# A change to a kernel

A Trainium2 kernel in raw Bass. Each change is traced through the code before it is run; then its result is given, and at the end why.

## The inputs

From the reference program:

~~~python
D_MODEL = 1024
BATCH = 1
SEQ = 1024
DEPTH = 1
DEC_BATCH = 1
DEC_SEQ = 256
PAST_LEN = 128
F32 = jnp.float32
HEAD_DIM = 64
MIX_WIDTH = D_MODEL
N_HEADS_A = MIX_WIDTH // (2 * HEAD_DIM)
WIDTH_A = N_HEADS_A * HEAD_DIM
N_HEADS_B = MIX_WIDTH // (2 * HEAD_DIM)
N_KV_B = N_HEADS_B // 4
WIDTH_B = N_HEADS_B * HEAD_DIM
KV_WIDTH_B = N_KV_B * HEAD_DIM
IN_COLS = 3 * WIDTH_A + WIDTH_B + 2 * KV_WIDTH_B
SPLITS = (WIDTH_A, 2 * WIDTH_A, 3 * WIDTH_A, 3 * WIDTH_A + WIDTH_B, 3 * WIDTH_A + WIDTH_B + KV_WIDTH_B)
DILATED_PATTERNS = ((128, 1), (512, 4), (2048, 16))
ROPE_THETA = 500000.0
ROPE_DIMS_A = HEAD_DIM // 4
AXIAL_THETA = 10000.0
GRID_W = 64
Q_BLOCK = 128
N_GROUPS = 4
EXPERTS_PER_GROUP = 8
N_EXPERTS = N_GROUPS * EXPERTS_PER_GROUP
TOP_K_IN_GROUP = 2
D_EXPERT = D_MODEL // 2
MOE_BLOCK = 128
EPS = 1e-6
NEG = -1e30
kernel_name = 'hybrid_dilated_axial_hmoe_encoder'
_drawn_inputs = setup_inputs
def setup_inputs(seed: int = 0) -> dict:
    key = jax.random.key(seed)
    ks = jax.random.split(key, 26)
    D = D_MODEL
    nrm = jax.random.normal
    return {
        'x_prompt': nrm(ks[0], (BATCH, SEQ, D), F32),
        'x_sample': nrm(ks[1], (DEC_BATCH, DEC_SEQ, D), F32),
        'c_prompt': nrm(ks[2], (BATCH, D), F32),
        'c_sample': nrm(ks[3], (DEC_BATCH, D), F32),
        'ln1_g': 1.0 + 0.05 * nrm(ks[4], (DEPTH, D), F32),
        'ln2_g': 1.0 + 0.05 * nrm(ks[5], (DEPTH, D), F32),
        'w_ada': 0.5 * D ** -0.5 * nrm(ks[6], (DEPTH, D, 6 * D), F32),
        'b_ada': 0.02 * nrm(ks[7], (DEPTH, 6 * D), F32),
        'w_in': D ** -0.5 * nrm(ks[8], (DEPTH, D, IN_COLS), F32),
        'w_out': MIX_WIDTH ** -0.5 * nrm(ks[9], (DEPTH, MIX_WIDTH, D), F32),
        'qn_g': 1.0 + 0.05 * nrm(ks[10], (DEPTH, HEAD_DIM), F32),
        'kn_g': 1.0 + 0.05 * nrm(ks[11], (DEPTH, HEAD_DIM), F32),
        'on_a_g': 1.0 + 0.05 * nrm(ks[12], (DEPTH, WIDTH_A), F32),
        'on_b_g': 1.0 + 0.05 * nrm(ks[13], (DEPTH, WIDTH_B), F32),
        'w_rg': D ** -0.5 * nrm(ks[14], (DEPTH, D, N_GROUPS), F32),
        'b_rg': 0.01 * nrm(ks[15], (DEPTH, N_GROUPS), F32),
        'w_re': D ** -0.5 * nrm(ks[16], (DEPTH, D, N_EXPERTS), F32),
        'b_re': 0.01 * nrm(ks[17], (DEPTH, N_EXPERTS), F32),
        'w1': D ** -0.5 * nrm(ks[18], (DEPTH, N_EXPERTS, D, D_EXPERT), F32),
        'w3': D ** -0.5 * nrm(ks[19], (DEPTH, N_EXPERTS, D, D_EXPERT), F32),
        'w2': D_EXPERT ** -0.5 * nrm(ks[20], (DEPTH, N_EXPERTS, D_EXPERT, D), F32),
        'lnf_g': 1.0 + 0.05 * nrm(ks[21], (D,), F32),
        'w_adaf': 0.5 * D ** -0.5 * nrm(ks[22], (D, 2 * D), F32),
        'b_adaf': 0.02 * nrm(ks[23], (2 * D,), F32),
    }
def setup_inputs(seed=0):
    import zlib
    import numpy as np
    out = dict(_drawn_inputs(seed))
    spreads = {}
    factors = {'ln1_g': 4.974,
     'ln2_g': 3.299,
     'qn_g': 8.0,
     'kn_g': 8.0,
     'on_a_g': 4.43,
     'on_b_g': 4.625,
     'b_rg': 37.895,
     'b_re': 8.0}
    for name, (base, spread) in spreads.items():
        noise = np.random.default_rng([zlib.crc32(name.encode()), seed]).standard_normal(out[name].shape)
        drawn = base * np.exp(spread * noise) if base else spread * noise
        out[name] = jnp.asarray(drawn.astype(out[name].dtype))
    for name, factor in factors.items():
        out[name] = (out[name] * factor).astype(out[name].dtype)
    return out
~~~

## The kernel

This version passes the check below. Parts that the changes do not touch are left out, as marked.

~~~python
from contextlib import ExitStack
import numpy as np
import concourse.bass as bass
from concourse import mybir
F32 = mybir.dt.float32
F32R = mybir.dt.float32r
BF16 = mybir.dt.bfloat16
I32 = mybir.dt.int32
ALU = mybir.AluOpType
ACT = mybir.ActivationFunctionType
AX = mybir.AxisListType
P = 128
D = 1024
KC = D // P
S0, S1 = 1024, 256
T = S0 + S1
NT = T // P
NT0 = S0 // P
HD = 64
NHA = NHB = 8
NKVB = 2
NKH = NHA + NKVB
WA = NHA * HD
IN_COLS = 3 * WA + WA + 2 * NKVB * HD
EPS = 1e-6
NG, EPG, NE, FE = 4, 8, 32, 512
HALF = 512
SCALE = HD ** -0.5
VW = HD + 1
BW = HD + 2
VA = NHA * VW
WIN = 256
NOV = (2 * T) // P - 1
NBLK = NE + NOV
NRAW, NEXTRA = 12, 8
BLOCKS = [(0, 512), (512, 1024), (1024, 1536), (1536, 2048), (2048, 2304)]
class Steps:
    def __init__(self, eng, sem):
        self.eng, self.sem, self.base, self.n = eng, sem, 0, 0
# ... lines 40 to 50 left out
class Memory:
# ... lines 52 to 58 left out
    def sb(self, name, shape, dt=F32):
        return self.ctx.enter_context(self.nc.sbuf_tensor(f"{self.prefix}_{name}", shape, dt))
    def ps(self, name, shape=(P, 512), dt=F32):
        return self.ctx.enter_context(self.nc.psum_tensor(f"{self.prefix}_{name}", list(shape), dt))
    def sem(self, name):
        self.owned.append(self.nc.alloc_semaphore(f"{self.prefix}_{name}"))
        return self.owned[-1]
# ... lines 66 to 72 left out
def stage_modulation(nc, w_hi, w_lo, cT, first, x_all, c_all, w_ada, b_ada, ln1_g, w_in, rope_tab, qn_g, kn_g, mods):
    NR = 10
    WHALF = IN_COLS // 2
    NV, NC, NWC = 2, 2 * KC, 2 * KC
    with ExitStack() as ctx:
# ... lines 78 to 80 left out
        ident = m.sb("ident", [2, 2])
# ... lines 82 to 131 left out
        def _(dve):
# ... lines 133 to 144 left out
            for n in range(NWC):
                k, half = divmod(n, 2)
                cols = slice(half * WHALF, (half + 1) * WHALF)
# ... lines 148 to 179 left out
def stage_projection(nc, w_hi, w_lo, cT, first, x_all, mods, rope_tab, w_ada, b_ada, w_adaf, b_adaf, ln2_g, lnf_g, q_dram, k_dram, v_dram):
    CW, KS, NR = 256, 4, 2
    with ExitStack() as ctx:
# ... lines 183 to 190 left out
        ident = m.sb("ident", [P, P])
# ... lines 192 to 205 left out
        PLACE = (slice(0, 512), slice(512, 1024), None, slice(1024, 1536), slice(1536, 1792))
        vectors = [(w_ada, b_ada, v * D, {4: ln2_g}.get(v)) for v in range(2, 6)] + [(w_adaf, b_adaf, 0, None), (w_adaf, b_adaf, D, lnf_g)]
        PARTS = [(v, part) for v in range(len(vectors)) for part in range(D // CW)]
# ... lines 209 to 213 left out
        PLACES = [(t, n) for t in range(NT) for n in ((3, 4, 0, 1, 2) if t == LAST else (0, 1, 2, 3, 4))]
        PLACE_OF = {place: g for g, place in enumerate(PLACES)}
# ... lines 216 to 227 left out
        def _(sp):
# ... lines 229 to 232 left out
            def load_ring(i):
                part, c = divmod(i, KC // KS)
# ... lines 235 to 240 left out
            def load_bias(i):
                v, part = PARTS[i]
                _, b, c0, norm = vectors[v]
                cols = slice(c0 + part * CW, c0 + (part + 1) * CW)
# ... lines 245 to 251 left out
            def store_row(i):
                v, part = PARTS[i]
# ... lines 254 to 262 left out
            def body(t, b, u, s_next, last):
# ... lines 264 to 270 left out
                for n in order(last):
# ... lines 272 to 284 left out
                    dst, c, w = stores[n]
# ... lines 286 to 289 left out
                    rows = values[:].rearrange("p h d -> p (h d)") if n == 2 else stage[:, PLACE[n]]
# ... lines 291 to 321 left out
        def _(act):
# ... lines 323 to 333 left out
            def body(t, b, u, s_next, last):
                if not last:
                    square(t + 1, 1 - b, u + b)
                for n in order(last):
                    lo, hi = BLOCKS[n]
# ... lines 339 to 435 left out
        def _(pe):
# ... lines 437 to 443 left out
            def modulate(i):
                if i >= NSLOT:
                    return
                part, c = divmod(i, KC // KS)
                pe.wait_ge(ring_loaded[i % NR], 16 * (i // NR + 1))
                if part >= 2 and c == 0:
                    pe.wait_ge(group_added, KS * (part - 1))
# ... lines 451 to 458 left out
            def body(t, b, u, s_next, last):
                pe.wait_ge(hT_ready, t + 1)
                for n in order(last):
                    lo, hi = BLOCKS[n]
                    if PLACE_OF[t, n] >= 4:
                        t0, n0 = PLACES[PLACE_OF[t, n] - 4]
                        pe.wait_ge(bank_read[n0], t0 + 2)
# ... lines 466 to 477 left out
class Ahead:
    def __init__(self, m):
        self.raw, self.ident = m.sb("raw", [P, NRAW, D]), m.sb("ident", [P, P])
        self.gain = m.sb("gain", [P, KC])
        self.raw_loaded, self.w_loaded = m.sems("raw_loaded", NRAW), m.sems("w_loaded", KC)
        self.o_loaded, self.x_loaded, self.gain_loaded = m.sems("o_loaded", 2), m.sems("x_loaded", 2), m.sem("gain_loaded")
    def load_weights(self, sp, w_out, on_a_g, on_b_g, x_all):
        half = P // 2
        sp.dma_start(self.gain[0:half, :], on_a_g.rearrange("(p k) -> p k", k=KC)).then_inc(self.gain_loaded, 16)
        sp.dma_start(self.gain[half:P, :], on_b_g.rearrange("(p k) -> p k", k=KC)).then_inc(self.gain_loaded, 16)
        for k in range(KC):
            sp.dma_start(self.raw[:, k, :], w_out.rearrange("(p k) n -> p k n", k=KC)[:, k, :]).then_inc(self.w_loaded[k], 16)
        for t in range(2):
            sp.dma_start(self.raw[:, KC + 2 + t, :], x_all[t * P:(t + 1) * P, :]).then_inc(self.x_loaded[t], 16)
    def load_o(self, sp, o_dram):
        for t in range(2):
            sp.dma_start(self.raw[:, KC + t, :], o_dram[t * P:(t + 1) * P, :]).then_inc(self.o_loaded[t], 16)
def stage_dilated(nc, ahead, kT_b, kL_b, v2_b, parts_b, qT_b, ident_f, ident, fold, q_dram, k_dram, v_dram, count_tab, branches, y_dram):
    near_dram, far_dram = branches
    HP, STEPS = NHA // 2, NT0 + 1
    LAST = NHA * STEPS
    PAD = 64
    KW = PAD + S0 + PAD + S1
    SAMPLE = PAD + S0 + PAD
# ... lines 502 to 514 stand in the diff
        sc = [m.ps(f"sc{i}") for i in range(2)]
# ... lines 516 to 526 stand in the diff
        def turns(i):
# ... lines 528 to 533 stand in the diff
            return range(i, i + 1) if i < 7 else range(2 * i - 7, 2 * i - 5)
# ... lines 535 to 543 stand in the diff
            sp.wait_ge(pads_made, 5)
            sp.dma_start(v_near[64:P, 0].rearrange("p h d -> p (h d)"), va[0:64, :]).then_inc(v_loaded, 16)
            sp.dma_start(v_near[:, 1:NT0].rearrange("p t h d -> p t (h d)"), va[64:S0 - 64, :].rearrange("(t p) n -> p t n", p=P)
                         ).then_inc(v_loaded, 16)
            sp.dma_start(v_near[0:64, NT0].rearrange("p h d -> p (h d)"), va[S0 - 64:S0, :]).then_inc(v_loaded, 16)
            for g in range(2):
                sp.dma_start(v_far[:, 4 * g:4 * g + 4].rearrange("p c h d -> p c (h d)"),
# ... lines 551 to 570 stand in the diff
                    sp.dma_start(far_dram[g * 512:(g + 1) * 512, h, :].rearrange("(p c) d -> p c d", c=4),
                                 ob[:, b, 4 * g:4 * g + 4, 1, :]).then_inc(stored[b], 16)
                sp.dma_start(near_dram[0:S0, h, :].rearrange("(t p) d -> p t d", p=P), ob[:, b, 0:NT0, 0, :]).then_inc(stored[b], 16)
# ... lines 574 to 580 stand in the diff
            pool.memset(v_near[:, 0], 0.0).then_inc(pads_made, 1)
# ... lines 582 to 588 stand in the diff
                pool.wait_ge(q_hi, h + 1)
                pool.tensor_tensor(parts_q[:, h % 2, :, 1, :], q[:, :, cols], parts_q[:, h % 2, :, 0, :].bitcast(F32), ALU.subtract
                                   ).then_inc(q_lo, 1)
            for kv in range(NKVB):
                pool.wait_ge(b_hi, 2 * kv + 1)
                pool.tensor_tensor(parts_k[:, kv, :, 2, :], k[:, :, kv * HD:(kv + 1) * HD], parts_k[:, kv, :, 0, :].bitcast(F32), ALU.subtract
                                   ).then_inc(b_lo, 1)
                if kv == 0:
                    pool.wait_ge(b_hi, 2)
                    pool.tensor_tensor(parts_b[:, :, 1, :].rearrange("p (t a) d -> p t a d", a=2), q[:, 0:4, P:2 * P].rearrange("p t (a d) -> p t a d", d=HD),
                                       parts_b[:, :, 0, :].rearrange("p (t a) d -> p t a d", a=2).bitcast(F32), ALU.subtract).then_inc(b_lo, 1)
            pool.wait_ge(b_hi, 4)
            for kv in range(NKVB):
                step = pool.tensor_tensor(v2_b[:, :, kv, 1, :], q[:, :, kv * HD:(kv + 1) * HD], v2_b[:, :, kv, 0, :].bitcast(F32),
                                          ALU.subtract)
            step.then_inc(b_lo, 1)
# ... lines 605 to 611 stand in the diff
                for c in range(2):
                    step = act.copy(parts_k[:, h % 2, :, c, :], k[:, :, cols])
                step.then_inc(k_hi, 1)
                act.wait_ge(q_loaded[h // 2], 16)
                act.copy(parts_q[:, h % 2, :, 0, :], q[:, :, cols]).then_inc(q_hi, 1)
            def split_hi_b(kv):
                act.wait_ge(kv_loaded, 32)
                act.wait_ge(turned, NGR * (NHA - 1 + kv))
                for c in range(2):
                    step = act.copy(parts_k[:, kv, :, c, :], k[:, :, kv * HD:(kv + 1) * HD])
                step.then_inc(b_hi, 1)
                if kv == 0:
                    act.wait_ge(qb_loaded, 16)
                    act.copy(parts_b[:, :, 0, :].rearrange("p (t a) d -> p t a d", a=2), q[:, 0:4, P:2 * P].rearrange("p t (a d) -> p t a d", d=HD)).then_inc(b_hi, 1)
                    return
                for i in range(NKVB):
                    step = act.copy(v2_b[:, :, i, 0, :], q[:, :, i * HD:(i + 1) * HD])
                step.then_inc(b_hi, 1)
            def keep_turned(h, i):
                n = NGR * h + i
                what, t0, w = turns(i)
                act.wait_ge(turned, n + 1)
                if i == 0 and h >= 2:
                    act.wait_ge(scores_ready, STEPS * (h - 1))
                if what == 2:
# ... lines 637 to 642 stand in the diff
                    act.copy(kL[:, h % 2, c:c + w * P], gp[n % 2][:, 0:w * P]).then_inc(turn_kept, 1)
            def keep_turned_b(i):
                n = NGR * NHA + i
                kv, what, t0 = TURNS_B[i]
                act.wait_ge(turned, n + 1)
                if what == "q":
                    act.copy(qT_b[:].rearrange("p h t -> p (h t)"), gp[n % 2][:]).then_inc(turn_kept, 1)
                    return
                dst = kT_b if what == "k" else kL_b
                if kv is None:
                    act.copy(dst[:, :, S0:T], gp[n % 2][:].rearrange("p (k t) -> p k t", k=NKVB)).then_inc(turn_kept, 1)
                else:
                    act.copy(dst[:, kv, t0 * P:(t0 + 4) * P], gp[n % 2][:]).then_inc(turn_kept, 1)
            def exp(n):
                h, i = divmod(n, STEPS)
                act.wait_ge(masked, n + 1)
                if n >= 2:
                    act.wait_ge(tp_ready, n - 1)
                for x in range(2):
                    step = act.activation(prob[:, n % 2, x, :], s[:, n % 2, x, :], ACT.Exp, bias=ob[:, h % 2, i, x, HD + 1:BW], scale=-1.0)
                step.then_inc(exped, 1)
            act.wait_ge(zeros_made, 1)
            act.activation(warm[:], zeros[:, 0:1], ACT.Exp)
            split_hi(0)
            act.wait_ge(pads_made, 5)
# ... lines 668 to 689 left out
        def _(dve):
            dve.wait_ge(id_made, 2)
            dve.tensor_copy(ident[:], ident_f[:]).then_inc(id_ready, 1)
            dve.tensor_tensor(fold[:], ident_f[:, 0:HD], ident_f[:, HD:P], ALU.add).then_inc(id_ready, 1)
            dve.memset(parts_k[:, :, :, 3, :].bitcast(F32), 0.0).then_inc(pads_made, 1)
            for z in (kT, kL):
                dve.memset(z[:, :, 0:PAD].bitcast(F32), 0.0)
                dve.memset(z[:, :, PAD + S0:SAMPLE].bitcast(F32), 0.0).then_inc(pads_made, 1)
            def mask(n):
                h, i = divmod(n, STEPS)
                if n == 0:
                    dve.wait_ge(counts_loaded, 16)
                if i == 0 and h >= 2:
                    dve.wait_ge(stored[h % 2], 64 * (h // 2))
                dve.wait_ge(scores_ready, n + 1)
                if n >= 2:
                    dve.wait_ge(exped, n - 1)
                for x in range(2):
                    if i == NT0:
                        table = 5 + x
                    elif x == 0:
                        table = 0 if i == 0 else 2 if i == NT0 - 1 else 1
                    else:
                        table = 3 + i // 4
                    step = dve.tensor_tensor_reduce(s[:, n % 2, x, :], sc[n % 2][:, x * WIN:(x + 1) * WIN], counts[:, table, :], -SCALE, 3e38,
                                                    ALU.add, ALU.min, ob[:, h % 2, i, x, HD + 1:BW])
                step.then_inc(masked, 1)
            def keep_pT(n):
                dve.wait_ge(tp_ready, n + 1)
                if n >= 2:
                    dve.wait_ge(pv_ready, n - 1)
                dve.tensor_copy(pT[:, n % 2].rearrange("p c t -> p (c t)"), tp[n % 2][:]).then_inc(pT_kept, 1)
            def keep_o(g):
                h, j = divmod(g, 3)
# ... lines 724 to 729 stand in the diff
                if n + 2 < LAST:
                    mask(n + 2)
                keep_pT(n)
                if n >= 3 and n % 3 == 1:
                    keep_o(n // 3 - 1)
            keep_o(LAST // 3 - 1)
        @block.tensor
        def _(pe):
# ... lines 738 to 746 stand in the diff
                    elif what == 0:
                        src = parts_k[:, h % 2, t0 + t, 0:2].rearrange("p a d -> p (a d)")
                    else:
                        src = parts_k[:, h % 2, t0 + t, 2:4].rearrange("p a d -> p (a d)")
                    mm = pe.transpose(gp[n % 2][:, t * P:(t + 1) * P].bitcast(F32R), src, ident[:])
                mm.then_inc(turned, 1)
            def turn_b(i):
                n = NGR * NHA + i
                kv, what, t0 = TURNS_B[i]
                pe.wait_ge(b_lo, 2 if what == "q" else 1 if kv == 0 else 3)
                pe.wait_ge(turn_kept, n - 1)
                for j in range(4):
                    of, t = (j // 2, NT0 + j % 2) if kv is None else (kv, t0 + j)
                    if what == "q":
                        src = parts_b[:, j].rearrange("p a d -> p (a d)")
                    elif what == "k":
                        src = parts_k[:, of, t, 0:2].rearrange("p a d -> p (a d)")
                    else:
                        src = parts_k[:, of, t, 2:4].rearrange("p a d -> p (a d)")
                    mm = pe.transpose(gp[n % 2][:, j * P:(j + 1) * P].bitcast(F32R), src, ident[:])
                mm.then_inc(turned, 1)
            def scores(n):
                h, i = divmod(n, STEPS)
# ... lines 770 to 788 stand in the diff
                if n >= 2:
                    pe.wait_ge(pT_kept, n - 1)
                for j in range(4):
                    mm = pe.transpose(tp[n % 2][:, j * P:(j + 1) * P], prob[:, n % 2, j // 2, (j % 2) * P:(j % 2 + 1) * P], ident_f[:])
                mm.then_inc(tp_ready, 1)
            def values(n):
                h, i = divmod(n, STEPS)
                g = n // 3
                pe.wait_ge(pT_kept, n + 1)
                if n == 0:
                    pe.wait_ge(v_loaded, 16 * 6)
                if n % 3 == 0 and g >= 2:
                    pe.wait_ge(o_kept, g - 1)
# ... lines 802 to 811 left out
                mm.then_inc(pv_ready, 1)
            pe.wait_ge(id_ready, 2)
            pe.wait_ge(pads_made, 5)
# ... lines 815 to 818 left out
            for n in range(LAST):
# ... lines 820 to 822 left out
                p_transposes(n)
                if h + 1 < NHA:
                    for j in turns_at(i):
                        turn(h + 1, j)
                else:
                    for j in turns_b_at(i):
                        turn_b(j)
# ... lines 830 to 838 stand in the diff
    STEPS = [(u, hh) for u, (t, _) in enumerate(UNITS) for hh in (range(G) if MAIN[t] else (None,))]
    LAST, NU = len(STEPS), len(UNITS)
    FIRST_OF = {u: min(n for n, (w, _) in enumerate(STEPS) if w == u) for u in range(NU)}
    END_OF = {u: max(n for n, (w, _) in enumerate(STEPS) if w == u) + 1 for u in range(NU)}
    def chunks(u):
        return (NT0, 0) if MAIN[UNITS[u][0]] else (2, NT0)
    def before(t):
        return sum(MAIN[:t])
    def branch_loads(t):
        return sum(32 if MAIN[i] else 16 for i in range(t % 2, t + 1, 2))
    with ExitStack() as ctx:
        m = Memory(nc, ctx, "gqa")
        q = m.sb("q", [P, 2, WA])
        parts, qT = (parts0, m.sb("parts", [P, NHB, 2, HD], F32R)), (qT0, m.sb("qT", [P, G, P], F32R))
        s, prob = m.sb("s", [P, 2, S0]), m.sb("prob", [P, 2, S0])
        p_hi, p_lo = m.sb("p_hi", [P, 2, NT0, G, P], F32R), m.sb("p_lo", [P, 2, NT0, G, P], F32R)
        oT = m.sb("oT", [P, 2, G, P])
        neg_max, den, rden = m.sb("neg_max", [P, 2, G]), m.sb("den", [P, 4, G]), m.sb("rden", [P, 2, G])
        o = m.sb("o", [P, 2, 2, WA])
# ... lines 858 to 863 stand in the diff
        tp = [m.ps(f"tp{i}") for i in range(2)]
        ot, gp = m.ps("ot"), m.ps("gp")
        names = ("consts", "mso_ready", "rso_ready", "normed", "q_hi", "q_lo", "used", "qT_kept", "scores_ready", "masked", "exped",
                 "pv_ready", "oT_kept", "rden_ready", "o_ready", "gapped", "weighted", "summed", "rsum_ready", "merged", "lowest")
        (consts, mso_ready, rso_ready, normed, q_hi, q_lo, used, qT_kept, scores_ready, masked, exped, pv_ready, oT_kept, rden_ready,
         o_ready, gapped, weighted, summed, rsum_ready, merged, lowest) = (m.sem(n) for n in names)
        tp_ready, hi_kept, lo_kept = m.sems("tp_ready", 2), m.sems("hi_kept", 2), m.sems("lo_kept", 2)
        q_loaded, stored, joined, parts_loaded = (m.sems("q_loaded", 2), m.sems("stored", 2), m.sems("joined", 2),
# ... lines 872 to 882 left out
        def halves(dst, u, hh, half):
# ... lines 884 to 886 left out
            return (dst[:, u % 2, 0:2, 2 * half:2 * half + 2, :], tp[half][:].rearrange("p (h c t) -> p c h t", h=2, t=P))
        @block.sync
        def _(sp):
            def load_q(t):
                sp.dma_start(q[:, t % 2, :], q_dram[TILES[t] * P:(TILES[t] + 1) * P, WA:2 * WA]).then_inc(q_loaded[t % 2], 16)
            def load_branches(t):
                rows = slice(TILES[t] * P, (TILES[t] + 1) * P)
                sp.dma_start(near[:, t % 2], near_dram[rows]).then_inc(parts_loaded[t % 2], 16)
                if MAIN[t]:
                    sp.dma_start(far[:, t % 2], far_dram[rows]).then_inc(parts_loaded[t % 2], 16)
            load_q(1)
            load_branches(0)
# ... lines 899 to 904 stand in the diff
                        sp.wait_ge(stored[b], 16)
                    ahead.load_o(sp, o_dram)
                if t + 1 < NT:
                    if t >= 1:
                        sp.wait_ge(merged, t)
                    load_branches(t + 1)
                sp.wait_ge(normed, 2 * t + 1)
                sp.dma_start(o_dram[TILES[t] * P:(TILES[t] + 1) * P, 0:WA], o[:, t % 2, 0, :]).then_inc(joined[t % 2], 16)
                if t + 3 < NT:
                    sp.wait_ge(q_lo, t + 1)
                    load_q(t + 3)
                sp.wait_ge(normed, 2 * t + 2)
                sp.dma_start(o_dram[TILES[t] * P:(TILES[t] + 1) * P, WA:2 * WA], o[:, t % 2, 1, :]).then_inc(stored[t % 2], 16)
# ... lines 918 to 927 stand in the diff
                if t >= 2:
                    pool.wait_ge(used, TURN["q", 2 * (t - 2) + 1] + 1)
                pool.tensor_copy(parts[t % 2][:, :, 0, :], v).then_inc(q_hi, 1)
                pool.wait_ge(q_hi, t)
                pool.tensor_tensor(parts[t % 2][:, :, 1, :], v, parts[t % 2][:, :, 0, :].bitcast(F32), ALU.subtract).then_inc(q_lo, 1)
            def join(t):
                b = t % 2
                pool.wait_ge(weighted, before(t) + 1)
                pool.tensor_tensor(near[:, b, :, 0:VW], near[:, b, :, 0:VW], weight[:, 0, :].unsqueeze(2).to_broadcast([P, NHA, VW]), ALU.mult)
                pool.tensor_tensor(far[:, b, :, 0:VW], far[:, b, :, 0:VW], weight[:, 1, :].unsqueeze(2).to_broadcast([P, NHA, VW]), ALU.mult
                                   ).then_inc(summed, 1)
                pool.wait_ge(summed, 2 * before(t) + 1)
                pool.tensor_tensor(near[:, b, :, 0:VW], near[:, b, :, 0:VW], far[:, b, :, 0:VW], ALU.add).then_inc(summed, 1)
            def divide(t):
# ... lines 942 to 945 left out
                pool.tensor_tensor(o[:, b, 0, :].rearrange("p (h d) -> p h d", d=HD), near[:, b, :, 0:HD],
                                   rsum[:].unsqueeze(2).to_broadcast([P, NHA, HD]), ALU.mult).then_inc(merged, 1)
# ... lines 948 to 967 left out
        def _(act):
            def exp(n):
                u, hh = STEPS[n]
                act.wait_ge(masked, n + 1)
                if n >= 2:
                    act.wait_ge(tp_ready[1], n - 1)
                if hh is not None:
                    act.activation(prob[:, n % 2, :], s[:, n % 2, :], ACT.Exp, bias=neg_max[:, u % 2, hh:hh + 1], scale=-1.0,
                                   accum_out=den[:, u % 4, hh:hh + 1]).then_inc(exped, 1)
# ... lines 977 to 1018 left out
        def _(dve):
# ... lines 1020 to 1031 left out
            def keep_lo(n):
                u, hh = STEPS[n]
                for half in range(2):
                    dve.wait_ge(hi_kept[half], n + 1)
                    lo, src = halves(p_lo, u, hh, half)
                    hi, _ = halves(p_hi, u, hh, half)
# ... lines 1038 to 1110 left out
        def _(pe):
# ... lines 1112 to 1138 left out
            def values(u, part, of):
# ... lines 1140 to 1146 left out
                lo, hi = part * n_ch // of, (part + 1) * n_ch // of
# ... lines 1148 to 1191 left out
def stage_output(nc, ahead, w1, w3, logits, o_dram, x_all, mods, w_rg, b_rg, w_re, b_re,
                 x1, h2_dram):
    NL = NG + NE
    with ExitStack() as ctx:
        m = Memory(nc, ctx, "out")
        w_hi, w_lo = m.sb("w_hi", [P, KC, D], F32R), m.sb("w_lo", [P, KC, D], F32R)
        ring, ring_loaded, gain, ident = ahead.raw, ahead.raw_loaded, ahead.gain, ahead.ident
# ... lines 1199 to 1272 left out
        def _(act):
            act.wait_ge(gain_loaded, 32)
            act.sem_inc(h2_stored, 16)
            def weights_hi(i):
                c, k = divmod(i, KC)
                cols = slice(c * HALF, (c + 1) * HALF)
# ... lines 1279 to 1305 left out
        def _(dve):
            dve.sem_inc(logits_kept, 1)
            def weights_lo(i):
                c, k = divmod(i, KC)
                cols = slice(c * HALF, (c + 1) * HALF)
# ... lines 1311 to 1396 left out
def stage_route(nc, extra, extra_loaded, w2, w3, logits, gates, slots, tokens, overflow):
# ... lines 1398 to 1400 left out
    with ExitStack() as ctx:
# ... lines 1402 to 1412 left out
        v1, v2, v3 = (m.sb(n, [P, NT]) for n in ("v1", "v2", "v3"))
# ... lines 1414 to 1419 left out
        before = m.sb("before", [P, NT + 1, NE], BF16)
# ... lines 1421 to 1428 left out
        own_sem, consts, subbed, exped, d_ready, e_ready, sel_ready, pos_ready, places_ready, tokens_ready = (
# ... lines 1430 to 1451 left out
        def _(sp):
            for n in range(NEXTRA):
                w, k = (w2[0], FE // P) if n < NEXTRA // 2 else (w3[1], KC)
                rows = slice(n, n + 1) if n < NEXTRA // 2 else slice(2 * n - NEXTRA, 2 * n - NEXTRA + 2)
# ... lines 1456 to 1565 left out
def stage_experts(nc, raw, raw_loaded, extra, extra_loaded, tokens, h2_dram, w1, w3, w2, y_dram):
    FC = FE // P
    CH, NSPL = D, 6
    with ExitStack() as ctx:
        m = Memory(nc, ctx, "exp")
        w_hi, w_lo = m.sb("w_hi", [P, NSPL, CH], F32R), m.sb("w_lo", [P, NSPL, CH], F32R)
        rows = m.sb("rows", [P, 2], I32)
# ... lines 1573 to 1577 left out
        ident = m.sb("ident", [P, P])
        pa, pb, thp = m.ps("pa"), m.ps("pb"), m.ps("thp")
        py, txp = m.ps("py", (P, D)), m.ps("txp", (P, D))
# ... lines 1581 to 1624 left out
        def _(sp):
            def body(e, b=None, turn=None):
                for c in chunks(e):
# ... lines 1628 to 1630 left out
                    dst, loaded, _ = raw_at(e, c)
# ... lines 1632 to 1811 left out
def stage_overflow(nc, tokens, overflow, h2_dram, w1, w3, w2, y_dram):
    FC = FE // P
    with ExitStack() as ctx:
        m = Memory(nc, ctx, "ovf")
        w1_sb, w3_sb, w2_sb = m.sb("w1", [P, KC, FE]), m.sb("w3", [P, KC, FE]), m.sb("w2", [P, FC, D])
        rows = m.sb("rows", [P, 1], I32)
        xg, xT = m.sb("xg", [P, D]), m.sb("xT", [P, KC, P])
        u, hm, hT, y = m.sb("u", [P, FE]), m.sb("hm", [P, FE]), m.sb("hT", [P, FC, P]), m.sb("y", [P, D])
        ident = m.sb("ident", [P, P])
        pa, pb, thp = m.ps("pa"), m.ps("pb"), m.ps("thp")
        py, txp = m.ps("py", (P, D)), m.ps("txp", (P, D))
# ... lines 1823 to 1905 left out
def stage_combine(nc, raw, gates, slots, x1, y_dram, mods, out):
    NY, NM, AHEAD = 3, 3, 4
    with ExitStack() as ctx:
# ... lines 1909 to 1913 left out
        rows = m.sb("rows", [P, NT, 2], I32)
        ident, gate = m.sb("ident", [P, P]), m.sb("gate", [P, NT, 2, P])
        mix = [m.ps(f"mix{i}", (P, D)) for i in range(NM)]
        names = ("eps_made", "id_made", "rows_ready", "gate_ready", "mixed", "gated", "x2_ready", "ms_ready", "rstd_ready", "scaled", "res_ready")
        (eps_made, id_made, rows_ready, gate_ready, mixed, gated, x2_ready, ms_ready, rstd_ready, scaled, res_ready) = (m.sem(n) for n in names)
# ... lines 1919 to 2016 left out
def hybrid_encoder_kernel(nc, x_all, c_all, ln1_g, ln2_g, w_ada, b_ada, w_in, w_out, qn_g, kn_g, on_a_g, on_b_g,
# ... lines 2018 to 2022 left out
    branches = scratch("near", (T, NHA, BW)), scratch("far", (S0, NHA, BW))
    o, h2 = scratch("o", (T, D)), scratch("h2", (T, D))
    y = scratch("y", (NBLK * P, D))
    with ExitStack() as ctx:
# ... lines 2027 to 2029 left out
        stage_modulation(nc, w_hi, w_lo, cT, first, x_all, c_all, w_ada, b_ada, ln1_g, w_in, rope_tab, qn_g, kn_g, mods)
        stage_projection(nc, w_hi, w_lo, cT, first, x_all, mods, rope_tab, w_ada, b_ada, w_adaf, b_adaf, ln2_g, lnf_g, q, k, v)
    late = ExitStack()
    ahead = Ahead(Memory(nc, late, "ahead"))
    with ExitStack() as ctx:
        m = Memory(nc, ctx, "kv")
        kT, kL, v2 = m.sb("kT", [P, NKVB, T], F32R), m.sb("kL", [P, NKVB, T], F32R), m.sb("v2", [P, NT, NKVB, 2, HD], F32R)
# ... lines 2037 to 2043 stand in the diff
        logits, gates = m.sb("logits", [P, NT, NG + NE]), m.sb("gates", [P, 2, NT])
        slots, tokens = m.sb("slots", [P, 2, NT], I32), m.sb("tokens", [P, NBLK], I32)
        overflow = m.sb("overflow", [1, NOV + 1], I32)
        with ExitStack() as ring_ctx:
            raw, raw_loaded = ahead.raw, ahead.raw_loaded
            stage_output(nc, ahead, w1, w3, logits, o, x_all, mods, w_rg, b_rg, w_re, b_re,
                         x1, h2)
# ... lines 2051 to 2053 left out
            stage_experts(nc, raw, raw_loaded, extra, extra_loaded, tokens, h2, w1, w3, w2, y)
# ... lines 2055 to 2063 left out
    for S in (S0, S1):
# ... lines 2065 to 2103 left out
~~~

## The check

Each version is built for the chip and then run in the instruction-level simulator with its race detector on. The run must end, and the outputs must be finite and agree with the reference within bounds. A version can fail by a data race, a semaphore race, a deadlock, NaN or inf, wrong values, a read of memory that it has not written, or a refusal by the build. The simulator fills memory that was never written with NaN and refuses most reads of bytes that still belong to an earlier tile.

## Change 1, to the kernel above

~~~diff
--- before.py
+++ after.py
@@ -502,13 +502,16 @@
     NGR = STEPS
     with ExitStack() as ctx:
         m = Memory(nc, ctx, "dil")
-        rows = ahead.raw[:].rearrange("p s d -> p (s d)")
-        q, k = (rows[:, i * NT * WA:(i + 1) * NT * WA].rearrange("p (t n) -> p t n", n=WA) for i in range(2))
+        flat = ahead.raw[:].rearrange("p s d -> p (s d)")
+        sizes = (NT * 2 * P, NT * 2 * P, 7 * WIN, WIN, (NT0 + 1) * VA)
+        q, k, counts, zeros, v_near = (flat[:, sum(sizes[:i]):sum(sizes[:i + 1])] for i in range(len(sizes)))
+        q, k = (z.rearrange("p (t n) -> p t n", n=2 * P) for z in (q, k))
+        counts, v_near = counts.rearrange("p (n w) -> p n w", w=WIN), v_near.rearrange("p (t h d) -> p t h d", h=NHA, d=VW)
+        far_k, far_l = m.sb("far_k", [P, 2, 4, WIN], F32R), m.sb("far_l", [P, 2, 4, WIN], F32R)
         parts_k = m.sb("parts_k", [P, 2, NT, 4, HD], F32R)
         parts_q = m.sb("parts_q", [P, 2, NT, 2, HD], F32R)
         qT, kT, kL = m.sb("qT", [P, 2, T], F32R), m.sb("kT", [P, 2, KW], F32R), m.sb("kL", [P, 2, KW], F32R)
-        v_near, v_far, v_sam = m.sb("v_near", [P, NT0 + 1, NHA, VW]), m.sb("v_far", [P, NT0, NHA, VW]), m.sb("v_sam", [P, 2, NHA, VW])
-        counts, zeros = rows[:, 2 * NT * WA:2 * NT * WA + 7 * WIN].rearrange("p (n w) -> p n w", w=WIN), rows[:, 2 * NT * WA + 7 * WIN:]
+        v_far, v_sam = m.sb("v_far", [P, NT0, NHA, VW]), m.sb("v_sam", [P, 2, NHA, VW])
         s, prob, pT = m.sb("s", [P, 2, 2, WIN]), m.sb("prob", [P, 2, 2, WIN]), m.sb("pT", [P, 2, 4, P])
         ob = m.sb("ob", [P, 2, STEPS, 2, BW])
         warm = m.sb("warm", [P, 1])
@@ -516,11 +519,11 @@
         tp = [m.ps(f"tp{i}") for i in range(2)]
         op = [m.ps(f"op{i}") for i in range(2)]
         gp = [m.ps(f"gp{i}") for i in range(2)]
-        names = ("id_made", "id_ready", "zeros_made", "pads_made", "zeros_stored", "counts_loaded", "v_loaded", "kv_loaded",
+        names = ("id_made", "id_ready", "zeros_made", "pads_made", "counts_loaded", "v_loaded", "kv_loaded",
                  "qb_loaded", "k_hi", "q_hi", "k_lo", "q_lo", "b_hi", "b_lo", "turned", "turn_kept", "scores_ready", "masked",
-                 "exped", "tp_ready", "pT_kept", "pv_ready", "o_kept")
-        (id_made, id_ready, zeros_made, pads_made, zeros_stored, counts_loaded, v_loaded, kv_loaded, qb_loaded, k_hi, q_hi,
-         k_lo, q_lo, b_hi, b_lo, turned, turn_kept, scores_ready, masked, exped, tp_ready, pT_kept, pv_ready, o_kept
+                 "exped", "tp_ready", "pT_kept", "pv_ready", "o_kept", "far_kept")
+        (id_made, id_ready, zeros_made, pads_made, counts_loaded, v_loaded, kv_loaded, qb_loaded, k_hi, q_hi,
+         k_lo, q_lo, b_hi, b_lo, turned, turn_kept, scores_ready, masked, exped, tp_ready, pT_kept, pv_ready, o_kept, far_kept
          ) = (m.sem(n) for n in names)
         q_loaded, k_loaded, stored = m.sems("q_loaded", HP), m.sems("k_loaded", HP), m.sems("stored", 2)
         block = ctx.enter_context(nc.Block())
@@ -528,6 +531,11 @@
             return i // 3, 4 * (i % 3), min(4, NT - 4 * (i % 3))
         TURNS_B = [(0, "k", 0), (0, "k", 4), (0, "low", 0), (0, "low", 4), (0, "q", 0), (1, "k", 0), (1, "k", 4), (1, "low", 0),
                    (1, "low", 4), (None, "k", NT0), (None, "low", NT0)]
+        FIRST_FAR = (0, 1, 3, 4)
+        def far_copy(h, i):
+            what, t0, w = turns(i)
+            dst = (far_k, far_l)[what][:, h % 2, :, t0 * P // 4:(t0 + w) * P // 4]
+            return dst, gp[(NGR * h + i) % 2][:, 0:w * P].rearrange("p (m c) -> p c m", c=4)
         def turns_at(i):
             return range((3 * i + 1) // 2, (3 * i + 4) // 2) if i < 6 else ()
         def turns_b_at(i):
@@ -535,9 +543,12 @@
         @block.sync
         def _(sp):
             def load_heads(hp):
-                cols = slice(hp * P, (hp + 1) * P)
-                sp.dma_start(k[:, :, cols], k_dram[:, cols].rearrange("(t p) n -> p t n", p=P)).then_inc(k_loaded[hp], 16)
-                sp.dma_start(q[:, :, cols], q_dram[:, cols].rearrange("(t p) n -> p t n", p=P)).then_inc(q_loaded[hp], 16)
+                cols, at = slice(hp * P, (hp + 1) * P), slice(hp % 2 * P, (hp % 2 + 1) * P)
+                if hp >= 2:
+                    sp.wait_ge(k_lo, 2 * hp - 2)
+                    sp.wait_ge(q_lo, 2 * hp - 2)
+                sp.dma_start(k[:, :, at], k_dram[:, cols].rearrange("(t p) n -> p t n", p=P)).then_inc(k_loaded[hp], 16)
+                sp.dma_start(q[:, :, at], q_dram[:, cols].rearrange("(t p) n -> p t n", p=P)).then_inc(q_loaded[hp], 16)
             load_heads(0)
             sp.dma_start(counts.rearrange("p n w -> p (n w)"), count_tab).then_inc(counts_loaded, 16)
             va = v_dram[:, 0:VA]
@@ -551,20 +562,18 @@
                              va[g * 512:(g + 1) * 512, :].rearrange("(p c) n -> p c n", c=4)).then_inc(v_loaded, 16)
             sp.dma_start(v_sam[:].rearrange("p t h d -> p t (h d)"), va[S0:T, :].rearrange("(t p) n -> p t n", p=P)
                          ).then_inc(v_loaded, 16)
-            for hp in range(1, HP):
-                load_heads(hp)
-            sp.wait_ge(zeros_made, 1)
-            sp.dma_start(y_dram[NE * P:NBLK * P, :].rearrange("(p b) (r d) -> p (b r) d", p=P, d=WIN),
-                         zeros[:].unsqueeze(1).to_broadcast([P, NOV * D // WIN, WIN])).then_inc(zeros_stored, 16)
+            load_heads(1)
             for h in range(NHA):
                 b = h % 2
-                if h == 2:
-                    sp.wait_ge(k_lo, 2)
+                if h in (1, 3):
+                    load_heads(2 + h // 2)
+                if h == 4:
+                    sp.wait_ge(k_lo, 6)
                     sp.dma_start(k[:, :, 0:P], k_dram[:, WA:WA + P].rearrange("(t p) n -> p t n", p=P)).then_inc(kv_loaded, 16)
-                    sp.wait_ge(q_lo, 2)
+                    sp.wait_ge(q_lo, 6)
                     sp.dma_start(q[:, :, 0:P], v_dram[:, VA:VA + P].rearrange("(t p) n -> p t n", p=P)).then_inc(kv_loaded, 16)
-                if h == 4:
-                    sp.wait_ge(q_lo, 4)
+                if h == 6:
+                    sp.wait_ge(q_lo, 8)
                     sp.dma_start(q[:, 0:4, P:2 * P], q_dram[0:P, WA:2 * WA].rearrange("p (t n) -> p t n", n=P)).then_inc(qb_loaded, 16)
                 for g in range(2):
                     sp.wait_ge(o_kept, 3 * h + 2 + g)
@@ -574,7 +583,6 @@
                 sp.dma_start(near_dram[S0:T, h, :].rearrange("(t p) d -> p t d", p=P), ob[:, b, NT0, :, :]).then_inc(stored[b], 16)
             for b in range(2):
                 sp.wait_ge(stored[b], 64 * (NHA // 2))
-            sp.wait_ge(zeros_stored, 16)
         @block.gpsimd
         def _(pool):
             make_identity(nc, pool, ident_f, id_made)
@@ -582,7 +590,7 @@
             pool.memset(v_near[:, NT0], 0.0).then_inc(pads_made, 1)
             pool.memset(zeros[:], 0.0).then_inc(zeros_made, 1)
             for h in range(NHA):
-                cols = slice(h * HD, (h + 1) * HD)
+                cols = slice(h % 4 * HD, (h % 4 + 1) * HD)
                 pool.wait_ge(k_hi, h + 1)
                 pool.tensor_tensor(parts_k[:, h % 2, :, 2, :], k[:, :, cols], parts_k[:, h % 2, :, 0, :].bitcast(F32), ALU.subtract
                                    ).then_inc(k_lo, 1)
@@ -605,7 +613,7 @@
         @block.scalar
         def _(act):
             def split_hi(h):
-                cols = slice(h * HD, (h + 1) * HD)
+                cols = slice(h % 4 * HD, (h % 4 + 1) * HD)
                 act.wait_ge(k_loaded[h // 2], 16)
                 if h >= 2:
                     act.wait_ge(turned, NGR * (h - 1))
@@ -637,6 +645,8 @@
                     act.copy(qT[:, h % 2, t0 * P:(t0 + w) * P], gp[n % 2][:, 0:w * P]).then_inc(turn_kept, 1)
                     return
                 c = SAMPLE if t0 == NT0 else PAD + t0 * P
+                if h and t0 < NT0:
+                    act.copy(*far_copy(h, i))
                 if what == 0:
                     act.copy(kT[:, h % 2, c:c + w * P], gp[n % 2][:, 0:w * P]).then_inc(turn_kept, 1)
                 else:
@@ -724,6 +734,9 @@
                 dve.wait_ge(pv_ready, 3 * (g + 1))
                 dve.tensor_copy(ob[:, h % 2, 3 * j:3 * j + 3, :, 0:VW],
                                 op[g % 2][:, 0:6 * VW].rearrange("p (s x d) -> p s x d", x=2, d=VW)).then_inc(o_kept, 1)
+            for i in FIRST_FAR:
+                dve.wait_ge(turned, i + 1)
+                dve.tensor_copy(*far_copy(0, i)).then_inc(far_kept, 1)
             mask(0)
             mask(1)
             for n in range(LAST):
@@ -738,9 +751,11 @@
             def turn(h, i):
                 n = NGR * h + i
                 what, t0, w = turns(i)
-                pe.wait_ge(q_lo if what == 2 else k_lo, h + 1)
+                pe.wait_ge(q_lo if what == 2 else k_lo if what else k_hi, h + 1)
                 if n >= 2:
                     pe.wait_ge(turn_kept, n - 1)
+                    if h == 0 and i - 2 in FIRST_FAR:
+                        pe.wait_ge(far_kept, FIRST_FAR.index(i - 2) + 1)
                 for t in range(w):
                     if what == 2:
                         src = parts_q[:, h % 2, t0 + t].rearrange("p a d -> p (a d)")
@@ -770,19 +785,24 @@
                 b = h % 2
                 if i == 0:
                     pe.wait_ge(turn_kept, NGR * (h + 1))
+                if n == 0:
+                    pe.wait_ge(far_kept, len(FIRST_FAR))
                 if n >= 2:
                     pe.wait_ge(masked, n - 1)
                 for x in range(2):
+                    near_keys = slice(SAMPLE, SAMPLE + WIN) if i == NT0 else slice(i * P, i * P + WIN)
+                    hi, lo = kT[:, b, near_keys], kL[:, b, near_keys]
                     if i == NT0:
-                        rows, keys = slice(S0 + x * P, S0 + (x + 1) * P), slice(SAMPLE, SAMPLE + WIN)
+                        rows = slice(S0 + x * P, S0 + (x + 1) * P)
                     elif x == 0:
-                        rows, keys = slice(i * P, (i + 1) * P), slice(i * P, i * P + WIN)
+                        rows = slice(i * P, (i + 1) * P)
                     else:
                         g, c = divmod(i, 4)
-                        rows, keys = slice(g * 512 + c, (g + 1) * 512, 4), slice(PAD + c, PAD + S0, 4)
+                        rows = slice(g * 512 + c, (g + 1) * 512, 4)
+                        hi, lo = far_k[:, b, c, :], far_l[:, b, c, :]
                     out = sc[n % 2][:, x * WIN:(x + 1) * WIN]
-                    pe.matmul(out, qT[:, b, rows], kT[:, b, keys], start=True, stop=False)
-                    mm = pe.matmul(out, qT[:, b, rows], kL[:, b, keys], start=False, stop=True)
+                    pe.matmul(out, qT[:, b, rows], hi, start=True, stop=False)
+                    mm = pe.matmul(out, qT[:, b, rows], lo, start=False, stop=True)
                 mm.then_inc(scores_ready, 1)
             def p_transposes(n):
                 pe.wait_ge(exped, n + 1)
@@ -830,9 +850,10 @@
                 if n:
                     values(n - 1)
             values(LAST - 1)
-def stage_grouped(nc, ahead, w_out, on_a_g, on_b_g, x_all, kT, kL, v2, parts0, qT0, ident_f, ident, fold, q_dram, branches, o_dram):
+def stage_grouped(nc, y_dram, ahead, w_out, on_a_g, on_b_g, x_all, kT, kL, v2, parts0, qT0, ident_f, ident, fold, q_dram, branches, o_dram):
     near_dram, far_dram = branches
     G = NHB // NKVB
+    NZ = NOV
     TILES = (0, 1, 2, NT0, 3, 4, NT0 + 1, 5, 6, 7)
     MAIN = [tile < NT0 for tile in TILES]
     UNITS = [(t, kv) for t in range(NT) for kv in range(NKVB)]
@@ -858,6 +879,8 @@
         near, far = m.sb("near", [P, 2, NHA, BW]), m.sb("far", [P, 2, NHA, BW])
         low, gap, weight = m.sb("low", [P, NHA]), m.sb("gap", [P, 2, NHA]), m.sb("weight", [P, 2, NHA])
         rsum = m.sb("rsum", [P, NHA])
+        zeros = m.sb("zeros", [P, WIN])
+        zeros_made, zeros_stored = m.sem("zeros_made"), m.sem("zeros_stored")
         zero, neghalf = m.sb("zero", [P, 1]), m.sb("neghalf", [P, 1])
         osq, mso, rso = m.sb("osq", [P, WA]), m.sb("mso", [P, 2]), m.sb("rso", [P, 2])
         sc = [m.ps(f"sc{i}", (P, S0)) for i in range(2)]
@@ -899,6 +922,12 @@
             load_q(2)
             ahead.load_weights(sp, w_out, on_a_g, on_b_g, x_all)
             for t in range(NT):
+                if 1 <= t < 1 + NZ:
+                    if t == 1:
+                        sp.wait_ge(zeros_made, 1)
+                    part = slice(NE * P + (t - 1) * NOV * P // NZ, NE * P + t * NOV * P // NZ)
+                    sp.dma_start(y_dram[part, :].rearrange("(p b) (r d) -> p (b r) d", p=P, d=WIN),
+                                 zeros[:].unsqueeze(1).to_broadcast([P, NOV * D // (WIN * NZ), WIN])).then_inc(zeros_stored, 16)
                 if t == 4:
                     for b in range(2):
                         sp.wait_ge(joined[b], 16)
@@ -918,10 +947,12 @@
             for b in range(2):
                 sp.wait_ge(stored[b], 16 * (NT // 2))
                 sp.wait_ge(joined[b], 16 * (NT // 2))
+            sp.wait_ge(zeros_stored, 16 * NZ)
         @block.gpsimd
         def _(pool):
             pool.memset(zero[:], 0.0).then_inc(consts, 1)
             pool.memset(neghalf[:], -0.5).then_inc(consts, 1)
+            pool.memset(zeros[:], 0.0).then_inc(zeros_made, 1)
             def split_q(t):
                 pool.wait_ge(q_loaded[t % 2], 16 * ((t - 1) // 2 + 1 if t % 2 else t // 2))
                 v = q[:, t % 2, :].rearrange("p (h d) -> p h d", d=HD)
@@ -2037,7 +2068,7 @@
         partsB, qTB = m.sb("parts", [P, NHB, 2, HD], F32R), m.sb("qT", [P, NHB // NKVB, P], F32R)
         ident_f, ident, fold = ahead.ident, m.sb("ident", [P, P], F32R), m.sb("fold", [P, HD])
         stage_dilated(nc, ahead, kT, kL, v2, partsB, qTB, ident_f, ident, fold, q, k, v, count_tab, branches, y)
-        stage_grouped(nc, ahead, w_out, on_a_g, on_b_g, x_all, kT, kL, v2, partsB, qTB, ident_f, ident, fold, q, branches, o)
+        stage_grouped(nc, y, ahead, w_out, on_a_g, on_b_g, x_all, kT, kL, v2, partsB, qTB, ident_f, ident, fold, q, branches, o)
     with ExitStack() as ctx:
         m = Memory(nc, ctx, "route")
         x1 = m.sb("x1", [P, NT * D])
~~~

### Trace

1. Hunks in order.
- Stage_dilated layout: `flat` is cut into q, k, counts, zeros and v_near. `far_k` and `far_l` are new SBUF tiles, and the v_near tile goes.
- Semaphores: `zeros_stored` leaves and `far_kept` comes.
- `FIRST_FAR` and `far_copy` are new.
- `load_heads` uses two column places with waits on `k_lo` and `q_lo`. The y zeroing leaves this stage, and the kv and qb loads move to h == 4 and h == 6.
- Pool and Scalar `cols` become `h % 4`.
- Scalar makes far copies for h ≥ 1, and Vector makes four for head 0.
- TensorE `turn` waits `k_hi` for what == 0 and `far_kept`. `scores` reads far_k/far_l.
- Stage_grouped: `y_dram` argument, `NZ = NOV`, a zeros tile, two semaphores, zero stores in the t loop, and a final wait.
- Call site: passes `y`.

2. Layout. The sizes are 10·256 = 2560, 2560, 7·256 = 1792, 256 and 9·520 = 4680. They end at 11848, inside NRAW·D = 12288. The views stay disjoint. `v_near` slot 0 is [P, 8, 65] by the rearrange, so the memsets and the three v loads address the same shapes as before. `zeros[:]` still has its memset and `zeros_made` before the warm activation. In dilated SBUF, 18720 bytes leave and 2·2·4·256·4 = 16384 come, so it shrinks.

3. Are columns reused before they have been read? Pair 2 (heads 4, 5) lands in columns 0:128, where heads 0 and 1 lived. Its load waits `k_lo` and `q_lo` ≥ 2·2−2 = 2. Each of those increments follows the Pool subtraction, which itself waits `k_hi` or `q_hi`, so both readers of heads 0 and 1 are done. Pair 3 waits 4, which covers heads 2 and 3. With `cols = slice(h % 4 * HD, ...)`, head 5 reads 64:128 and head 6 reads 128:192, and both match. The kv load into 0:128 waits 6 (heads 4, 5), and qb into 128:256 waits `q_lo` 8 (heads 6, 7). These close.

4. Do the SP waits stall? At h = 1 SP has passed `o_kept` 3 (head 0), and `k_lo` 2 needs only pair 0's load. At h = 3 `k_lo` 4 needs pair 1, loaded before the loop. At h = 4 the value 6 needs pair 2, issued at h = 1. At h = 6 the value 8 needs pair 3, issued at h = 3. Stores of heads 0 to 5 are issued before h = 6, so `mask`'s `stored` waits are served. Where Scalar calls `split_hi_b(0)`, which waits `qb_loaded`, is in left-out lines, so that interleaving stays open.

5. Far copies. `far_copy(h, i)` for i = 0 has what = 0, t0 = 0, w = 4. The destination is `[:, h%2, :, 0:128]`, and the source is 512 columns viewed "p c m" as [P, 4, 128]. Entry (c, m) is token 4m + c, the same as the old slice `PAD + c` step 4. i = 1 fills 128:256, and i = 2 has t0 = 8, excluded by `t0 < NT0`. i = 3 and 4 do the same for far_l. All 256 columns of both tiles are written before they are read.

6. Order for heads ≥ 1. Scalar writes the far tile and then the kT copy, which increments `turn_kept`. The Scalar queue is FIFO, and `scores` waits `turn_kept` NGR·(h+1). Overwriting slot h % 2 comes after i == 0 with its wait on `scores_ready` STEPS·(h−1), so head h−2's reads are done.

7. Head 0. Vector waits `turned` 1, 2, 4, 5. TensorE at i = 2, 3, 5, 6 waits `far_kept` 1, 2, 3, 4 before overwriting the bank. Vector's copy of i = 3 needs `turned` 4, and turn 3 needs `far_kept` 2, so there is no cycle. `scores(0)` waits 4. These are legal PSUM reads for Vector.

8. One suspicion remains there: Scalar's `keep_turned(0, 0)` and Vector's first far copy both wait on `turned` 1 and read the same bank gp[0]. The Trainium skill's PSUM page says that ScalarE and VectorE reads of one bank and quadrant at once collide, reads against reads included. No printed semaphore orders the two. TensorE is held off, but the two readers may overlap if Scalar arrives in time, and its calling lines are left out. Whether the check counts two reads as a conflict is not shown. It stands as a possible fault.

9. TensorE's weaker wait: what == 0 reads `parts_k[..., 0:2]`, both written by Scalar, with `k_hi` attached to the second copy. That is enough. what == 1 reads 2:4, where slot 2 needs `k_lo` (kept) and slot 3 was memset under `pads_made`.

10. Stage_grouped space. `zeros` adds 1024 bytes. The printed tiles sum to: ahead 49696, kv 37632, q/parts/qT 10240, s and prob 16384, p_hi and p_lo 65536, oT 4096, o 8192, near and far 8448, zeros 1024, osq 2048. That makes 203296 bytes plus a few hundred, against about 212992. It fits as far as printed.

11. Zero stores. NOV = 2·1280/128 − 1 = 19, so `NZ = NOV` is 19. Each part is rows NE·P + (t−1)·128 up to NE·P + t·128, 128 rows. "(p b)" gives b = 1, and the view is [P, 4, 256]. The source broadcast is NOV·D // (WIN·NZ) = 4 copies of 256, so shapes agree.

12. How many are issued? The guard is `if 1 <= t < 1 + NZ`, that is 1 ≤ t < 20, inside `for t in range(NT)`. NT = T // P = 1280 // 128 = 10, so t runs 0 to 9.
- t = 0: none.
- t = 1: waits `zeros_made` 1 and issues part 0, rows from 4096.
- t = 5: issues part 4.
- t = 9: issues part 8, and the loop ends.

That is nine DMAs, and `zeros_stored` reaches 9·16 = 144.

13. After the loop: `sp.wait_ge(zeros_stored, 16 * NZ)` asks for 16·19 = 304. Could another increment supply the rest? The semaphore is created in this hunk by `m.sem("zeros_stored")`, and the only `then_inc(zeros_stored, 16)` printed is the one in the guarded branch. The dilated stage's old one was removed with its own semaphore. SP stops at 144 of 304, the block never closes, and stage_output never starts. Parts 9 to 18 of y are also never zeroed, but that is not reached.

14. Remaining: `zeros_made` in grouped is incremented once by the Pool memset before the t = 1 wait. `y` is passed second, after nc, and the signature takes `y_dram` second, after nc. Both match.

15. Weighing. The wait for 304 with only 144 ever posted hangs on every schedule. The Scalar/Vector shared read of a gp bank in head 0 comes earlier in the run but depends on timing and on whether two reads count, so it ranks second. The forecast is a hang at the end of SP's program in stage_grouped.

Verdict before the run: it deadlocks (chance of passing: 3 in 100).

### Result

The version failed with a data race.

~~~text
PsumBankConflict: PSUM bank conflict (core 0): Activation READ(dil_gp0) and the earlier DVE READ(dil_gp0) both use PSUM bank 6, partitions 0-31, and nothing orders them: the earlier instruction is DVE instruction #455 and engine Activation is only synchronized with DVE instructions through #454.
Prior Instruction I-4273 : DVE TensorCopy wait:S[dil_turned]>=1 out=[dt.float32r@dil_far_k_set:[[2048, 128], [256, 4], [1, 128]]] in=[dt.float32@dil_gp0_set:[[512, 128], [1, 4], [4, 128]]]  update:S[dil_far_kept]++1
Current Instruction I-3724 : ACT TensorCopy wait:S[dil_turned]>=1 out=[dt.float32r@dil_kT_set+64:[[2816, 128], [1, 512]]] in=[dt.float32@dil_gp0_set:[[512, 128], [1, 512]]]  update:S[dil_turn_kept]++1
~~~

## Trying a fix

Step 8 found it: I-4273 is Vector's first `far_copy`, I-3724 Scalar's `kT` copy for i = 0. Both wait `dil_turned` 1 and read `dil_gp0`. Scalar must wait `far_kept` at each `FIRST_FAR` turn. Step 13's hidden shortfall, 144 of 304, is mended too.

~~~diff
--- before.py
+++ after.py
@@ -642,4 +642,6 @@
                 if i == 0 and h >= 2:
                     act.wait_ge(scores_ready, STEPS * (h - 1))
+                if h == 0 and i in FIRST_FAR:
+                    act.wait_ge(far_kept, FIRST_FAR.index(i) + 1)
                 if what == 2:
                     act.copy(qT[:, h % 2, t0 * P:(t0 + w) * P], gp[n % 2][:, 0:w * P]).then_inc(turn_kept, 1)
@@ -923,10 +925,11 @@
             ahead.load_weights(sp, w_out, on_a_g, on_b_g, x_all)
             for t in range(NT):
-                if 1 <= t < 1 + NZ:
-                    if t == 1:
-                        sp.wait_ge(zeros_made, 1)
-                    part = slice(NE * P + (t - 1) * NOV * P // NZ, NE * P + t * NOV * P // NZ)
-                    sp.dma_start(y_dram[part, :].rearrange("(p b) (r d) -> p (b r) d", p=P, d=WIN),
-                                 zeros[:].unsqueeze(1).to_broadcast([P, NOV * D // (WIN * NZ), WIN])).then_inc(zeros_stored, 16)
+                if t == 1:
+                    sp.wait_ge(zeros_made, 1)
+                if t >= 1:
+                    for z in range((t - 1) * NZ // (NT - 1), t * NZ // (NT - 1)):
+                        part = slice(NE * P + z * NOV * P // NZ, NE * P + (z + 1) * NOV * P // NZ)
+                        sp.dma_start(y_dram[part, :].rearrange("(p b) (r d) -> p (b r) d", p=P, d=WIN),
+                                     zeros[:].unsqueeze(1).to_broadcast([P, NOV * D // (WIN * NZ), WIN])).then_inc(zeros_stored, 16)
                 if t == 4:
                     for b in range(2):
~~~

Scalar now follows Vector at turns 0, 1, 3 and 4; Vector waits only `turned`, whose turns need earlier `turn_kept` and `far_kept` counts, so no cycle forms. The nine tiles t = 1 to 9 issue 19 parts, hence 304. The main remaining risk is `qb_loaded`: its load waits for head 5's `o_kept`, while the call of `split_hi_b(0)` is left out. SBUF space looks sufficient. Chance of passing: 77 in 100.

The patched version passed the check.

The pass confirms that both hunks together satisfy the check; no run tested either alone, and the patched version was not run on a chip. The `far_kept` wait cures the conflict and keeps Vector's part of the change. It gives up the overlap of the two copies in head 0. The part loop posts 19 increments for the wait of 304. The `qb_loaded` risk rested on a left-out call and did not show.

## Why change 1 failed

The deciding rule is in the message and on the Trainium skill's PSUM page: two engines must not access one bank and quadrant together, reads against reads included. Before the change, as far as printed, only Scalar read `gp` in stage_dilated, and `turn_kept` held TensorE back.

The second fault has its own rule: a wait for a count needs that many increments posted, and a guarded branch that issues one part per turn cannot issue more parts than the loop has turns.

A chip would be harmed when the reads overlap: the page measures `PSUM_COLLISION` and wrong data for ScalarE-read with VectorE-read. How often they overlap here is not run.

The trace in hindsight. Step 8 found the exact pair, then left it open: "Whether the check counts two reads as a conflict is not shown." The check runs a race detector, and the PSUM page cited in that same step includes reads against reads.

Step 15 then ranked it second because it "depends on timing". That was assumed: the message objects to missing ordering ("nothing orders them"), not to a measured overlap. The two printed waits on `turned` 1 do not order the readers, and no other printed wait does; the message shows that the left-out lines do not either. Stage_dilated also runs before stage_grouped.

The second fault, in steps 12 and 13, recounts correctly: nine DMAs give 144 against 304. The first run stopped before it, so the hang itself was never run. The patched version does not have it: its loop spreads all 19 parts over t = 1 to 9, and the wait for 304 is met.

To carry over. When a change lets another engine read or write a PSUM bank, look for waits that order the two engines' accesses to the same quadrant, directly or through a third engine. Waits that only hold TensorE back do not order two readers of the same TensorE result. Rank an unordered pair in an earlier stage ahead of a certain hang in a later one.
